# A change to a kernel

A Trainium2 kernel in Tile. Each change is traced through the code before it is run; then its result is given, and at the end why.

## The inputs

From the reference program:

~~~python
D_MODEL = 2048
BATCH = 1
SEQ = 256
DEPTH = 1
CONV_CH = D_MODEL // 2
CONV_K = 31
HEAD_DIM = 128
HEADS_PER_GROUP = 4
DILATED_GROUPS = ((128, 1), (512, 4), (2048, 16))
N_GROUPS = len(DILATED_GROUPS)
N_ATTN_HEADS = HEADS_PER_GROUP * N_GROUPS
ATTN_WIDTH = N_ATTN_HEADS * HEAD_DIM
ATTN_OUT_WIDTH = HEADS_PER_GROUP * HEAD_DIM
BAND_BLOCK = 128
OFF_Q = 2 * CONV_CH
OFF_K = OFF_Q + ATTN_WIDTH
OFF_V = OFF_K + ATTN_WIDTH
OFF_G = OFF_V + ATTN_WIDTH
IN_COLS = OFF_G + 2 * D_MODEL
PEER_HEADS = 8
PEER_NKEYS = 128
PEER_EXPERTS = PEER_NKEYS * PEER_NKEYS
PEER_TOPK = 16
PEER_QDIM = 256
PEER_HALF = PEER_QDIM // 2
PEER_CHUNK = 128
EPS = 1e-6
kernel_name = "hybrid_conv_dilatedattn_peer_adaln"
_drawn_inputs = setup_inputs
def setup_inputs(seed: int = 0) -> dict:
    key = jax.random.key(seed)
    ks = jax.random.split(key, 24)
    D, L = D_MODEL, DEPTH
    nrm = lambda k, shape, s: jax.random.normal(k, shape, jnp.float32) * s
    return {
        "x": nrm(ks[0], (BATCH, SEQ, D), 1.0),
        "c": nrm(ks[1], (BATCH, D), 1.0),
        "norm1_g": 1.0 + nrm(ks[2], (L, D), 0.02),
        "norm2_g": 1.0 + nrm(ks[3], (L, D), 0.02),
        "w_ada": nrm(ks[4], (L, D, 6 * D), 0.5 * D ** -0.5),
        "b_ada": nrm(ks[5], (L, 6 * D), 0.01),
        "w_in": nrm(ks[6], (L, D, IN_COLS), D ** -0.5),
        "conv_dw": nrm(ks[7], (L, CONV_K, CONV_CH), CONV_K ** -0.5),
        "conv_db": nrm(ks[8], (L, CONV_CH), 0.01),
        "conv_ln_g": 1.0 + nrm(ks[9], (L, CONV_CH), 0.02),
        "conv_ln_b": nrm(ks[10], (L, CONV_CH), 0.01),
        "w_conv_out": nrm(ks[11], (L, CONV_CH, D), CONV_CH ** -0.5),
        "b_conv_out": nrm(ks[12], (L, D), 0.01),
        "q_norm_g": 1.0 + nrm(ks[13], (L, N_ATTN_HEADS, HEAD_DIM), 0.02),
        "k_norm_g": 1.0 + nrm(ks[14], (L, N_ATTN_HEADS, HEAD_DIM), 0.02),
        "w_attn_o": nrm(ks[15], (L, ATTN_OUT_WIDTH, D), ATTN_OUT_WIDTH ** -0.5),
        "w_out": nrm(ks[16], (L, D, D), D ** -0.5),
        "peer_w_q": nrm(ks[17], (L, D, PEER_HEADS * PEER_QDIM), D ** -0.5),
        "peer_sub_keys": nrm(ks[18], (L, PEER_HEADS, 2, PEER_NKEYS, PEER_HALF), PEER_HALF ** -0.5),
        "peer_w_up": nrm(ks[19], (L, PEER_EXPERTS, D), D ** -0.5),
        "peer_w_down": nrm(ks[20], (L, PEER_EXPERTS, D), PEER_HEADS ** -0.5),
    }
def setup_inputs(seed=0):
    import zlib
    import numpy as np
    out = dict(_drawn_inputs(seed))
    spreads = {}
    factors = {'norm1_g': 8.0,
     'norm2_g': 22.509,
     'b_ada': 6.273,
     'conv_db': 35.296,
     'conv_ln_g': 25.219,
     'conv_ln_b': 52.955,
     'b_conv_out': 37.258,
     'q_norm_g': 8.0,
     'k_norm_g': 8.0}
    for name, (base, spread) in spreads.items():
        noise = np.random.default_rng([zlib.crc32(name.encode()), seed]).standard_normal(out[name].shape)
        drawn = base * np.exp(spread * noise) if base else spread * noise
        out[name] = __import__('jax').numpy.asarray(drawn.astype(out[name].dtype))
    for name, factor in factors.items():
        out[name] = (out[name] * factor).astype(out[name].dtype)
    return out
~~~

## The kernel

This version passes the check below. Parts that the changes do not touch are left out, as marked.

~~~python
from collections import deque
from contextlib import ExitStack
import concourse.bass as bass
import concourse.tile as tile
from concourse import mybir
from concourse._compat import with_exitstack
F32 = mybir.dt.float32
F32R = mybir.dt.float32r
BF = mybir.dt.bfloat16
I32 = mybir.dt.int32
U32 = mybir.dt.uint32
AF = mybir.ActivationFunctionType
OP = mybir.AluOpType
AX = mybir.AxisListType.X
PSUM = bass.MemoryType.PSUM
P = 128
T = 256
D = 2048
NK = D // P
ADA = 6 * D
CH = 1024
TAPS = 31
INC = 10752
OFF_Q, OFF_K, OFF_V, OFF_G = 2048, 3584, 5120, 6656
NH = 12
H8 = 8
TOPK = 16
EPS = 1e-6
NEG = -1e30
RATE = 0.75
EQ = 32
LA, LB = 3, 2
RAW_BUFS, HI_BUFS, LO_BUFS = (4, 3), 4, 3
class Unit:
    def __init__(self, load, halves):
        self.load = load
        self.halves = halves
        self.raw = None
        self.left = 0
        self.ring = 0
class Half:
    def __init__(self, mm, a=None, b=None, uses_raw_in="b", after=()):
        self.mm = mm
        self.a = a
        self.b = b
        self.rel = uses_raw_in
        self.after = list(after)
        self.pe = True
        self.hi = None
        self.lo = None
        self.unit = None
@with_exitstack
def layer_kernel(ctx, tc, x, c, norm1_g, norm2_g, w_ada, b_ada, w_in, conv_dw, conv_db, conv_ln_g,
# ... lines 54 to 57 left out
    def dap(t, off, ap):
        return bass.AP(tensor=t.tensor, offset=t.offset + off, ap=ap)
    consts = ctx.enter_context(tc.tile_pool(name="consts", bufs=1))
    main = ctx.enter_context(tc.tile_pool(name="main", bufs=1))
    dram = ctx.enter_context(tc.tile_pool(name="dram", bufs=1, space=bass.MemoryType.DRAM))
    x1_dram = dram.tile([P, 2, D], F32, name="x1_dram")
    def split_a(h, src):
        h.hi = main.tile([P, 1024], F32R, name="hi", tag="hi", bufs=HI_BUFS)
        nc.scalar.copy(h.hi, src)
    def split_b(h, src, eng):
        h.lo = main.tile([P, 1024], F32R, name="lo", tag="lo", bufs=LO_BUFS)
        eng.tensor_tensor(h.lo, src, h.hi.bitcast(F32), op=OP.subtract)
    turn = [0]
    def load_raw(ring=0):
        if ring == 0:
            return main.tile([P, 2048], F32, name="raw", tag="raw", bufs=RAW_BUFS[0])
        turn[0] += 1
        return wk.tile([P, 2048], F32, name="raw1", tag="c8" + "abc"[turn[0] % 3])
    def weight_unit(w_ap, mm, after=((), ()), pool_lo=(False, False)):
        u = Unit(None, [])
        def load():
            raw = load_raw()
            view = raw.rearrange("p (a b) -> p a b", a=4)
            if isinstance(w_ap, list):
                for i, ap in enumerate(w_ap):
                    part = view[32 * i:32 * (i + 1)] if ap.ap[0][1] == 32 else view[:, :, P * i:P * (i + 1)]
                    nc.sync.dma_start(part, ap)
            else:
                nc.sync.dma_start(view, w_ap)
            u.raw = raw
# ... lines 88 to 98 left out
    class Stream:
        def __init__(self):
            self.units = []
            self.halves = []
            self.loaded = 0
            self.na = self.nb = self.nm = 0
            self.tick = 0
            self.bg = [[], []]
            self.due = {}
            self.budget = 0.0
            self.rate = 1.2
            self.live = [0, 0]
        def add(self, u, load_before=0):
            self.units.insert(len(self.units) - load_before, u)
            u.left = len(u.halves)
            for h in u.halves:
                h.unit = u
                self.halves.append(h)
        def pump_loads(self):
            while self.loaded < len(self.units):
                u = self.units[self.loaded]
                if self.live[u.ring] == RAW_BUFS[u.ring]:
                    break
                self.live[u.ring] += 1
                u.load()
                self.loaded += 1
        def release(self, h):
            h.unit.left -= 1
            if h.unit.left == 0:
                self.live[h.unit.ring] -= 1
            self.pump_loads()
        def at(self, delay, fn):
            self.due.setdefault(self.tick + delay, []).append(fn)
        def spread(self, gen, q=0):
            self.bg[q].append([self.tick, gen])
        def step(self, q):
            item = self.bg[q][0]
            try:
                cost, delay = next(item[1])
            except StopIteration:
                self.bg[q].pop(0)
                return 0.0
            item[0] = self.tick + delay
            return cost
        def pop_bg(self):
            self.budget = min(self.budget + self.rate, 2 * self.rate)
            for q in (1, 0):
                while self.bg[q] and self.budget > 0 and self.bg[q][0][0] <= self.tick:
                    self.budget -= self.step(q)
        def finish(self, gen=None):
            for q in (0, 1):
                while self.bg[q] and (gen is None or any(i[1] is gen for i in self.bg[q])):
                    self.step(q)
        def run(self, upto=None):
            n = len(self.halves)
            end = n if upto is None else upto
            self.pump_loads()
            while self.nm < end:
                s = self.nm
                while self.na < min(s + LA + 1, n):
                    h = self.halves[self.na]
                    self.na += 1
                    if h.a:
                        h.a(h)
                        if h.rel == "a":
                            self.release(h)
                    while self.nb < self.na - (LA - LB):
                        self.emit_b()
                while self.nb < min(s + LB + 1, n):
                    self.emit_b()
                h = self.halves[s]
                if h.pe:
                    for fn in self.due.pop(self.tick, ()):
                        fn()
                h.mm(h)
                if h.rel == "m":
                    self.release(h)
                self.nm += 1
                if h.pe:
                    self.tick += 1
                for fn in reversed(h.after):
                    self.due.setdefault(self.tick, []).insert(0, fn)
                if h.pe:
                    self.pop_bg()
        def emit_b(self):
            h = self.halves[self.nb]
            self.nb += 1
            if h.b:
                h.b(h)
                if h.rel == "b":
                    self.release(h)
        def flush(self):
            while self.due:
                for fn in self.due.pop(min(self.due)):
                    fn()
    st = Stream()
    T2 = {}
    p1 = ExitStack()
    pc1 = p1.enter_context(tc.tile_pool(name="pc1", bufs=1))
    wk = p1.enter_context(tc.tile_pool(name="wk", bufs=1))
    stage = pc1.tile([P, P], F32, name="stage")
    stage2 = pc1.tile([80, P], F32, name="stage2")
    dwrow = [wk.tile([P, 512], F32, name="dwrow", tag=tag) for tag in ("yc", "bc")]
    def rows(t, off, n):
        return dap(t, off, [[P, n], [1, P]])
    def rows_perm(t, off):
        return dap(t, off, [[32, 16], [512, 4], [1, 32]])
    stage0 = pc1.tile([16, P], F32, name="stage0")
    nc.scalar.dma_start(stage0, rows(c, 0, 16))
    ident = consts.tile([P, P], F32, name="ident")
    ij = pc1.tile([P, P], I32, name="ij")
    nc.gpsimd.iota(ij, pattern=[[1, P]], base=0, channel_multiplier=-1)
    nc.vector.tensor_scalar(ident, ij, 0.0, None, op0=OP.is_equal)
    ones = consts.tile([P, P], F32, name="ones")
    nc.vector.memset(ones, 1.0)
    eps_col = consts.tile([P, 1], F32, name="eps_col")
# ... lines 215 to 223 left out
    big16 = main.tile([P, 2, D], F32, name="xin", tag="big16")
    h1 = {}
    ps0 = ExitStack()
    psz = ps0.enter_context(tc.tile_pool(name="psz0", bufs=1, space=PSUM))
    def zt(shape, name):
        return psz.tile(shape, F32, name=name, tag="z", bufs=4)
    def tt_(shape, name):
        return psz.tile(shape, F32, name=name, tag="t", bufs=4)
    cols = consts.tile([P, 112], F32, name="cols")
    cols2 = consts.tile([P, 80], F32, name="cols2")
    sc = consts.tile([P, NK], F32, name="silu_c")
    b1 = pc1.tile([P, 16], F32, name="b1")
    A1 = pc1.tile([P, NK], F32, name="A1")
    B1 = pc1.tile([P, NK], F32, name="B1")
    A2 = consts.tile([P, NK], F32, name="A2")
    B2 = consts.tile([P, NK], F32, name="B2")
    def ada_ap(col, k0):
        return dap(w_ada, k0 * P * ADA + col, [[ADA, P], [P * ADA, 4], [1, 512]])
    def ada_unit(col, k0, state, done=None, fast=True, late=False):
        u = Unit(None, [])
        u.ring = int(fast)
        def load():
            u.raw = load_raw(u.ring)
            nc.sync.dma_start(u.raw.rearrange("p (a b) -> p a b", a=4), ada_ap(col, k0))
        def mm(h):
            if k0 == 0:
                state["acc"] = (T2["pool"] if late else wk).tile([P, 2 if fast else 1, 512], F32, name="acc", tag="acc", bufs=2)
            for kk in range(4):
                k = k0 + kk
                src = u.raw[:, kk * 512:(kk + 1) * 512]
                acc = state["acc"][:, k % 2 if fast else 0]
                if fast:
                    if k < 2:
                        nc.vector.tensor_scalar(acc, src, sc[:, k:k + 1], None, op0=OP.mult)
                    else:
                        nc.vector.scalar_tensor_tensor(acc, src, sc[:, k:k + 1], acc, op0=OP.mult, op1=OP.add)
                elif k < 1:
                    nc.scalar.activation(acc, src, AF.Copy, scale=sc[:, k:k + 1])
                else:
                    nc.scalar.activation(src, src, AF.Copy, scale=sc[:, k:k + 1])
                    nc.gpsimd.tensor_tensor(acc, acc, src, op=OP.add)
            if fast and k0 == NK - 4:
                both = state["acc"]
                nc.vector.tensor_tensor(both[:, 0], both[:, 0], both[:, 1], op=OP.add)
        u.load = load
        u.halves = [Half(mm=mm, uses_raw_in="m", after=[done] if done else ())]
        h = u.halves[0]
        h.pe = False
        if not fast:
            h.a, h.mm, h.rel = mm, lambda h: None, "a"
        return u
    def col_sums(ps, acc, at, perm_cols=False):
        for j in range(4):
            nc.tensor.matmul(ps[:, at + j:at + j + 1], lhsT=acc[:, 0, j * P:(j + 1) * P], rhs=ones[:, 0:1],
                             start=True, stop=True)
    ssq = pc1.tile([P, 2], F32, name="ssq")
    rstd = pc1.tile([P, 2], F32, name="rstd")
    def rms1():
        junk = main.tile([P, 2, D], F32, name="junk", tag="hT_hi")
        for t in range(2):
            nc.scalar.activation(junk[:, t], big16[:, t], AF.Square, accum_out=ssq[:, t:t + 1])
        h1["hi"] = main.tile([P, NK, T], F32R, name="h1hi", tag="hT_hi")
        h1["lo"] = main.tile([P, NK, T], F32R, name="h1lo", tag="hT_lo")
        nc.scalar.activation(rstd, ssq, AF.Sqrt, scale=1.0 / D, bias=eps_col)
        nc.vector.reciprocal(rstd, rstd)
        for t in range(2):
            nc.vector.tensor_scalar(big16[:, t], big16[:, t], rstd[:, t:t + 1], None, op0=OP.mult)
    def h_chunk(src, k0, n, A, B, hi, lo, col_of):
        for k in range(k0, k0 + n, 2):
            pt = tt_([P, 2, T], "pt")
            for kk in range(2):
                for t in range(2):
                    nc.tensor.transpose(pt[:, kk, t * P:(t + 1) * P], col_of(src, t, k + kk), ident)
            for kk in range(2):
                q = k + kk
                tmp = wk.tile([P, 512], F32, name="htmp", tag="t2k", bufs=4)
                nc.scalar.activation(hi[:, q, :], pt[:, kk, :], AF.Identity, scale=A[:, q:q + 1], bias=B[:, q:q + 1])
                nc.vector.tensor_scalar(tmp[:, :T], pt[:, kk, :], A[:, q:q + 1], B[:, q:q + 1], op0=OP.mult, op1=OP.add)
                nc.vector.tensor_tensor(lo[:, q, :], tmp[:, :T], hi[:, q, :].bitcast(F32), op=OP.subtract)
    accs = {}
    def start_chunk(ch):
        ps = tt_([P, 8], "adaps")
        col_sums(ps, accs["s", ch]["acc"], 0)
        col_sums(ps, accs["h", ch]["acc"], 4)
        sl = slice(4 * ch, 4 * ch + 4)
        nc.vector.tensor_tensor(A1[:, sl], ps[:, 0:4], b1[:, sl], op=OP.add)
        nc.vector.tensor_tensor(A1[:, sl], A1[:, sl], cols[:, 16 + 4 * ch:20 + 4 * ch], op=OP.mult)
        nc.vector.tensor_tensor(B1[:, sl], ps[:, 4:8], cols[:, 32 + 4 * ch:36 + 4 * ch], op=OP.add)
        h_chunk(big16, 4 * ch, 4, A1, B1, h1["hi"], h1["lo"], lambda s, t, k: s[:, t, k * P:(k + 1) * P])
    def w_ap(w, ncols, k0, col):
        return dap(w, k0 * P * ncols + col, [[ncols, P], [P * ncols, 4], [1, 512]])
    def block_units(w, ncols, nk, col, act_hi, act_lo, done, ap=None, pool_lo=(False, False)):
        cell = {}
        units = []
        for k0 in range(0, nk, 4):
            def mm(n, hi, lo, k0=k0):
                if "ps" not in cell:
                    cell["ps"] = [zt([P, 512], "z") for _ in range(2)]
                for kk in range(2):
                    k = k0 + 2 * n + kk
                    first, last = k == 0, k == nk - 1
                    for t in range(2):
                        z = cell["ps"][t]
                        ah, al = act_hi(k, t), act_lo(k, t)
                        nc.tensor.matmul(z, lhsT=ah, rhs=hi[:, kk], start=first, stop=False)
                        nc.tensor.matmul(z, lhsT=ah, rhs=lo[:, kk], start=False, stop=False)
                        nc.tensor.matmul(z, lhsT=al, rhs=hi[:, kk], start=False, stop=last)
            after = ((), [lambda: done(cell["ps"])] if (done and k0 + 4 == nk) else ())
            units.append(weight_unit(ap(k0, col) if ap else w_ap(w, ncols, k0, col), mm, after, pool_lo))
        return units
    h_hi = lambda k, t: h1["hi"][:, k, t * P:(t + 1) * P]
    h_lo = lambda k, t: h1["lo"][:, k, t * P:(t + 1) * P]
    def in_block(col, done, **kw):
        return block_units(w_in, INC, NK, col, h_hi, h_lo, done, **kw)
    uT = wk.tile([P, 8, 30 + T], F32, name="uT", tag="uT")
    nc.gpsimd.memset(uT[:, :, 0:30], 0.0)
    def t2k(name, bufs=4):
        return wk.tile([P, 512], F32, name=name, tag="t2k", bufs=bufs)
    sg = {}
    def glu_gate(j):
        def done(z):
            for t in range(2):
                sg[j, t] = t2k("sg")
                nc.scalar.activation(sg[j, t], z[t], AF.Sigmoid)
        return done
    def glu(j):
        def done(z):
            for t in range(2):
                u = sg[j, t]
                nc.vector.tensor_tensor(u, z[t], u, op=OP.mult)
            def tr():
                for t in range(2):
                    pt = tt_([P, 4, P], "pu")
                    for i in range(4):
                        nc.tensor.transpose(pt[:, i, :], sg[j, t][:, i * P:(i + 1) * P], ident)
                    nc.scalar.copy(uT[:, 4 * j:4 * j + 4, 30 + t * P:30 + (t + 1) * P], pt)
                st.at(1, lambda: st.spread(conv(j)))
            st.at(2, tr)
        return done
    pq = ExitStack()
    pqp = pq.enter_context(tc.tile_pool(name="pq", bufs=1))
    vv = pqp.tile([P, 2, NH * P], F32, name="vv")
    qk = {(w, b): pqp.tile([P, 2 * 512], F32, name=f"{w}{b}") for w in "qk" for b in range(3)}
    oT = {}
    def head_T(w, h):
        return qk[w, h // 4].rearrange("p (h t) -> p h t", h=4)[:, h % 4]
    def qk_done(w, b, gcol):
        z = qk[w, b].rearrange("p (t c) -> p t c", t=2)
        qn = []
        for t in range(2):
            sq = t2k("sq")
            ss = pc1.tile([P, 4], F32, name="ss", tag="ss", bufs=4)
# ... lines 376 to 383 left out
        def tr():
            for t in range(2):
                pt = tt_([P, 4, P], "pqk")
                for i in range(4):
                    nc.tensor.transpose(pt[:, i, :], qn[t][:, i * P:(i + 1) * P], ident)
                g = cols2[:, gcol + 4 * b:gcol + 4 * b + 4]
                nc.vector.tensor_tensor(qk[w, b].rearrange("p (h t) -> p h t", h=4)[:, :, t * P:(t + 1) * P], pt,
                                        g[:, :, None].to_broadcast([P, 4, P]), op=OP.mult)
        st.at(2, tr)
    def part_unit(dst, col, ch, done=None, pool_lo=(True, True)):
        cell = {}
        def mm(n, hi, lo):
            if n == 0:
                cell["ps"] = [tt_([P, 512], "zv") for _ in range(2)]
            for t in range(2):
                z = cell["ps"][t]
                for kk in range(2):
                    k = 4 * ch + 2 * n + kk
                    nc.tensor.matmul(z, lhsT=h_hi(k, t), rhs=hi[:, kk], start=n == 0 and kk == 0, stop=False)
                    nc.tensor.matmul(z, lhsT=h_hi(k, t), rhs=lo[:, kk], start=False, stop=False)
                    nc.tensor.matmul(z, lhsT=h_lo(k, t), rhs=hi[:, kk], start=False, stop=n == 1 and kk == 1)
        def part_done():
            for t in range(2):
                if ch == 0:
                    nc.scalar.copy(dst[t], cell["ps"][t])
                else:
                    nc.vector.tensor_tensor(dst[t], cell["ps"][t], dst[t], op=OP.add)
            if done and ch == 3:
                done()
        return weight_unit(w_ap(w_in, INC, 4 * ch, col), mm, ((), [part_done]), pool_lo)
    def qk_unit(w, b, ch):
        col = OFF_Q if w == "q" else OFF_K
        return part_unit([qk[w, b][:, t * 512:(t + 1) * 512] for t in range(2)], col + b * 512, ch,
                         lambda: qk_done(w, b, 0 if w == "q" else 12))
    def v_unit(b, ch):
        return part_unit([vv[:, t, b * 512:(b + 1) * 512] for t in range(2)], OFF_V + b * 512, ch)
    first = [(CH, glu_gate(0)), (0, glu(0))]
    blocks = {col: in_block(col, done, pool_lo=(True, True)) for col, done in first}
    def ada_start(ch):
        s_state, h_state = {}, {}
        accs["s", ch], accs["h", ch] = s_state, h_state
        us = [ada_unit(D + ch * 512, k0, s_state) for k0 in range(0, NK, 4)]
        us += [ada_unit(ch * 512, k0, h_state) for k0 in range(0, NK, 4)]
        last = us[-1].halves[0]
        last.mm = lambda h, old=last.mm: (old(h), start_chunk(ch))
        return us
# ... lines 430 to 434 left out
    for ch in range(4):
# ... lines 436 to 439 left out
        ws = [ks[0], vs[0], ks[1], vs[1], ks[2], vs[2], qs[0], gs[0], qs[1], gs[1], qs[2]]
        for n, w in enumerate(ws):
            st.add(w, 3 if n == 0 else 0)
            m = len(ws) - 1
# ... lines 444 to 461 left out
    def small_1():
        pst = tt_([P, 112], "pst")
        nc.tensor.transpose(pst, stage[0:112, :], ident[0:112, 0:112])
        nc.vector.tensor_copy(cols, pst)
        nc.vector.tensor_scalar(b1, cols[:, 48:64], 1.0, None, op0=OP.add)
    dw = pc1.tile([P, 8, TAPS], F32, name="dw")
    masks = pc1.tile([P, 3, T], F32, name="masks")
    def small_2():
# ... lines 470 to 477 left out
        dist = wk.tile([P, T], I32, name="dist", tag="t2k", bufs=4)
        dmod = wk.tile([P, T], I32, name="dmod", tag="t2k", bufs=4)
        caus = wk.tile([P, T], F32, name="caus", tag="t2k", bufs=4)
# ... lines 481 to 490 left out
    gate_col = [consts.tile([P, NK], F32, name=f"gate_col{i}") for i in range(2)]
    def ada_rest(col, done, late=False):
        state = {}
        us = [ada_unit(col, k0, state, fast=False, late=late) for k0 in range(0, NK, 4)]
        us[-1].halves[0].after.append(lambda: st.at(3 if late else 5, lambda: done(state["acc"])))
        return us
    def gate_done(which, ch):
        def done(acc):
            ps = T2["ps"].tile([P, 8], F32, name="gateps2", tag="m", bufs=2) if which else tt_([P, 8], "gateps")
            col_sums(ps, acc, 0)
            nc.vector.tensor_tensor(gate_col[which][:, 4 * ch:4 * ch + 4], ps[:, 0:4],
                                    gate_b[which][:, 4 * ch:4 * ch + 4], op=OP.add)
        return done
    def mod2_done(dst, bias_at, ch):
        rows32 = slice(32 * ch, 32 * ch + 32)
        def done(acc):
            ps = tt_([P, NK], "mod2ps")
            for j in range(NK):
                nc.tensor.matmul(ps[rows32, j:j + 1], lhsT=acc[:, 0, 32 * j:32 * j + 32], rhs=ones[:, 0:1],
                                 start=True, stop=True)
            nc.vector.tensor_tensor(dst[rows32, :], ps[rows32, :], cols[rows32, bias_at:bias_at + 16], op=OP.add)
        return done
# ... lines 513 to 522 left out
    def add_units(us, ada_rate=0.0):
        for u in us:
            st.add(u)
            ada_turn[0] += ada_rate
            while ada_turn[0] >= 1.0 and ada_list:
                ada_turn[0] -= 1.0
                st.add(ada_list.pop())
    u2 = {}
    def conv(part):
        if part == 0:
            u2["uc"] = wk.tile([P, 8, T], F32, name="uc", tag="c8a")
# ... lines 534 to 543 left out
    def layer_norm():
        uc = u2["uc"]
        uf = uc.rearrange("p c t -> p (c t)")
        mean = wk.tile([P, T], F32, name="mean", tag="ln", bufs=2)
        ps = tt_([P, T], "lnps")
# ... lines 549 to 552 left out
        sq = wk.tile([P, 8, T], F32, name="sqc", tag="c8b")
        nc.scalar.activation(sq.rearrange("p c t -> p (c t)"), uf, AF.Square)
        yield 2.8, 3
        ps = tt_([P, T], "lnps")
        for i in range(8):
            nc.tensor.matmul(ps, lhsT=ones, rhs=sq[:, i], start=i == 0, stop=i == 7)
        rs = wk.tile([P, T], F32, name="rs", tag="ln", bufs=2)
        nc.scalar.activation(rs, ps, AF.Sqrt, scale=1.0 / CH, bias=eps_col)
# ... lines 561 to 565 left out
        u2["hi"] = wk.tile([P, 8, T], F32R, name="u2hi", tag="c8c")
        nc.scalar.copy(u2["hi"].rearrange("p c t -> p (c t)"), uf)
        yield 0.0, 1
        u2["lo"] = wk.tile([P, 8, T], F32R, name="u2lo", tag="c8b")
        nc.vector.tensor_tensor(u2["lo"], uc, u2["hi"].bitcast(F32), op=OP.subtract)
        yield 2.2, 0
    def attention():
        oT["t"] = wk.tile([P, 2, 4, T], F32R, name="oT", tag="c8c")
        oT_hi, oT_lo = oT["t"][:, 0], oT["t"][:, 1]
        for s in range(4):
            for t in range(2):
# ... lines 577 to 590 left out
                at = wk.tile([P, 2048], F32, name="att", tag="c8b")
                S = at[:, 0:3 * kw].rearrange("p (g k) -> p g k", g=3)
                col = pc1.tile([P, 4], F32, name="acol", tag="acol", bufs=2)
# ... lines 594 to 604 left out
                for i0 in range(0, n, 4):
                    m = min(4, n - i0)
                    pt = tt_([P, 4, P], "patt")
                    for i in range(m):
# ... lines 609 to 621 left out
    def gate_b_done(n):
        def done(z):
            if n == 0:
                merged["t"] = main.tile([P, 2, D], F32, name="merged", tag="big16")
            for t in range(2):
                nc.scalar.activation(merged["t"][:, t, n * 512:(n + 1) * 512], z[t], AF.Sigmoid)
        return done
    def attn_o_done(n):
        def done(z):
            for t in range(2):
                m = merged["t"][:, t, n * 512:(n + 1) * 512]
                nc.vector.tensor_tensor(m, z[t], m, op=OP.mult)
            if n == 3:
                st.spread(layer_norm())
        return done
    sga = {}
    def gate_a_done(n):
        def done(z):
            for t in range(2):
                sga[n, t] = t2k("sga")
                nc.scalar.activation(sga[n, t], z[t], AF.Sigmoid)
        return done
    bias_bc = []
    def load_bias(n):
        bias_bc.append(wk.tile([P, 512], F32, name="bc", tag="bc"))
        nc.gpsimd.dma_start(bias_bc[-1], dap(b_conv_out, n * 512, [[0, P], [1, 512]]))
    mT = {}
    def conv_out_done(n):
        def done(z):
# ... lines 651 to 655 left out
            for t in range(2):
                m = merged["t"][:, t, n * 512:(n + 1) * 512]
                tmp = wk.tile([P, 512], F32, name="yc", tag="yc")
# ... lines 659 to 661 left out
            def tr():
                for k in range(4 * n, 4 * n + 4, 2):
                    pt = tt_([P, 2, T], "pm")
                    for kk in range(2):
                        for t in range(2):
                            nc.tensor.transpose(pt[:, kk, t * P:(t + 1) * P],
                                                merged["t"][:, t, (k + kk) * P:(k + kk + 1) * P], ident)
                    nc.scalar.copy(mT["hi"][:, k:k + 2, :], pt)
                    nc.vector.tensor_tensor(mT["lo"][:, k:k + 2, :], pt, mT["hi"][:, k:k + 2, :].bitcast(F32),
                                            op=OP.subtract)
                if n == 3:
                    load_x1()
# ... lines 674 to 677 left out
    def open_pm():
        pq.close()
        pmp = pm.enter_context(tc.tile_pool(name="pm", bufs=1))
        mT["hi"] = pmp.tile([P, NK, T], F32R, name="mThi")
        mT["lo"] = pmp.tile([P, NK, T], F32R, name="mTlo")
    def row_bcast(dst, col, tmp_of, ps_of):
        for k0 in range(0, NK, 4):
            ps = ps_of()
            tmp = tmp_of()
            for i in range(4):
                nc.vector.tensor_scalar(tmp[:, i * P:(i + 1) * P], ident, col[:, k0 + i:k0 + i + 1], None, op0=OP.mult)
            nc.tensor.matmul(ps, lhsT=ones, rhs=tmp, start=True, stop=True)
            nc.scalar.copy(dst[:, k0 * P:(k0 + 4) * P], ps)
            yield 0.6, 1
    ssq2 = pc1.tile([P, 2, 4], F32, name="ssq2")
    def load_x1():
        x1c["t"] = main.tile([P, 2, D], F32, name="x1", tag="big16")
        for t in range(2):
            nc.gpsimd.dma_start(x1c["t"][:, t], x[0, t * P:(t + 1) * P, :])
    def out_ap(k0, n):
        return [dap(w_out, k0 * P * D + 512 * i + P * n, [[D, P], [P * D, 4], [1, P]]) for i in range(4)]
    def out_done(n):
        view = lambda v: v.rearrange("p (i j l) -> p j i l", i=4, j=4)
        of_row = lambda v: v.rearrange("p (i n j l) -> p n j i l", i=4, n=4, j=4)[:, n]
        def done(z):
            og = []
            for t in range(2):
# ... lines 705 to 708 left out
                junk = wk.tile([P, 512], F32, name="junk2", tag="yc")
# ... lines 710 to 712 left out
            if n == 0:
                for i in range(2):
                    x1c[i] = wk.tile([P, 8, T], F32, name="x1T", tag="c8" + "bc"[i])
            def tr():
                for m in range(2):
                    pt = tt_([P, 2, T], "px")
                    for kk in range(2):
                        for t in range(2):
                            nc.tensor.transpose(pt[:, kk, t * P:(t + 1) * P],
                                                og[t][:, (2 * m + kk) * P:(2 * m + kk + 1) * P], ident)
                    at = 4 * (n % 2) + 2 * m
                    nc.scalar.copy(x1c[n // 2][:, at:at + 2, :], pt)
# ... lines 725 to 758 left out
    def h2_start():
        nc.vector.tensor_scalar(A2, A2, 1.0, None, op0=OP.add)
        nc.vector.tensor_tensor(A2, A2, cols[:, 64:80], op=OP.mult)
    def h2():
        r2 = pc1.tile([P, 2], F32, name="r2")
# ... lines 764 to 767 left out
        diag = wk.tile([P, T], F32, name="diag", tag="ln", bufs=2)
# ... lines 769 to 772 left out
        rr = wk.tile([P, T], F32, name="rrow", tag="ln", bufs=2)
        nc.scalar.copy(rr, pr)
        qh["hi"] = main.tile([P, NK, T], F32R, name="h2hi", tag="hT_hi")
        qh["lo"] = main.tile([P, NK, T], F32R, name="h2lo", tag="hT_lo")
        def chunks(q):
            tmp = t2k("h2t").rearrange("p (c t) -> p c t", c=2)
            for c in range(2):
                nc.vector.scalar_tensor_tensor(tmp[:, c], x1c[(q + c) // 8][:, (q + c) % 8, :], A2[:, q + c:q + c + 1], rr,
                                               op0=OP.mult, op1=OP.mult)
            for c in range(2):
                nc.scalar.activation(qh["hi"][:, q + c, :], tmp[:, c], AF.Identity, bias=B2[:, q + c:q + c + 1])
            for c in range(2):
                nc.vector.scalar_tensor_tensor(qh["lo"][:, q + c, :], tmp[:, c], B2[:, q + c:q + c + 1],
                                               qh["hi"][:, q + c, :].bitcast(F32), op0=OP.add, op1=OP.subtract)
# ... lines 787 to 792 left out
        T2["ps"] = p2.enter_context(tc.tile_pool(name="psq", bufs=1, space=PSUM))
        T2["psy"] = p2.enter_context(tc.tile_pool(name="psy", bufs=1, space=PSUM))
        def rest():
            pm.close()
            p1.close()
            open_p2()
        st.at(6, rest)
    def open_p2():
        pool = p2.enter_context(tc.tile_pool(name="p2", bufs=1))
        T2["pool"] = pool
        CB[:] = [pool.tile([P, EQ * T], F32, name=f"C{i}") for i in range(2)]
# ... lines 804 to 807 left out
        it = pool.tile([P, P, 8], BF, name="iota_rep")
        nc.gpsimd.iota(it, pattern=[[1, P], [0, 8]], base=0, channel_multiplier=0, allow_small_or_imprecise_dtypes=True)
        T2["iota"] = it
        T2["e1T"] = pool.tile([P, T], BF, name="e1T")
        T2["e2T"] = pool.tile([P, T], BF, name="e2T")
        T2["gp"] = pool.tile([P, 3, T], BF, name="gp")
    def keys_t():
        for a0 in range(0, 16, 4):
            pt = T2["ps"].tile([P, 4, P], F32, name="kt", tag="m", bufs=2)
            for a in range(4):
                nc.tensor.transpose(pt[:, a, :], T2["keys"][:, (a0 + a) * P:(a0 + a + 1) * P], ident)
            nc.scalar.copy(T2["keysT"][:, a0 * P:(a0 + 4) * P], pt)
    def q_units(n):
        cell = {}
        units = []
        for j0 in range(0, NK, 4):
            def mm(half, hi, lo, j0=j0):
                if "ps" not in cell:
                    cell["ps"] = [T2["ps"].tile([P, 2, T], F32, name="qp", tag="qp", bufs=2) if n % 2 == 0 else
                                  T2["psy"].tile([P, 2, T], F32, name="qp", tag=f"y{i}0") for i in range(2)]
                for kk in range(2):
                    j = j0 + 2 * half + kk
                    for a in range(4):
                        z = cell["ps"][a // 2][:, a % 2, :]
                        wh, wl = hi[:, kk, a * P:(a + 1) * P], lo[:, kk, a * P:(a + 1) * P]
                        nc.tensor.matmul(z, lhsT=wh, rhs=qh["hi"][:, j, :], start=j == 0 and a % 2 == 0, stop=False,
                                         skip_group_check=True)
                        nc.tensor.matmul(z, lhsT=wh, rhs=qh["lo"][:, j, :], start=False, stop=False,
                                         skip_group_check=True)
                        nc.tensor.matmul(z, lhsT=wl, rhs=qh["hi"][:, j, :], start=False, stop=j == NK - 1,
                                         skip_group_check=True)
            aps = [dap(peer_w_q, (512 * i + 32 * j0) * D + n * 512, [[D, 32], [32 * D, 4], [1, 512]])
                   for i in range(4)]
            after = ((), [lambda: q_done(n, cell["ps"])] if j0 == NK - 4 else ())
            units.append(weight_unit(aps, mm, after))
        return units
    def q_done(n, ps):
# ... lines 845 to 850 left out
        def scores():
            for t in range(2):
                pt = T2["ps"].tile([P, 4, P], F32, name="sps", tag="m", bufs=2)
                for a in range(4):
                    nc.tensor.matmul(pt[:, a, :], lhsT=qpT[:, 4 * n + a, t * P:(t + 1) * P],
                                     rhs=T2["keysT"][:, (4 * n + a) * P:(4 * n + a + 1) * P], start=True, stop=True)
                nc.scalar.copy(scr[:, t * 2048 + n * 512:t * 2048 + (n + 1) * 512], pt.rearrange("p a n -> p (a n)"))
            st.spread(topk_keys(n))
            if n == 3:
                st.spread(topk_gen)
        st.at(3, scores)
    def top16(rows_, cost):
        for n in (0, 8):
            for vals, idx, src in rows_:
                nc.vector.max(vals[:, n:n + 8], src)
            for vals, idx, src in rows_:
                nc.vector.max_index(idx[:, n:n + 8], vals[:, n:n + 8], src)
            yield 4 * cost, 0
            if n == 0:
                for vals, idx, src in rows_:
                    nc.vector.match_replace(out=src, in_to_replace=vals[:, 0:8], in_values=src, imm_value=NEG)
    tk = {}
    def topk_keys(n):
        scr = T2["scr"]
        for t in range(2):
            if n == 0:
                both = T2["pool"].tile([P, 1, 512], F32, name="vals", tag="acc", bufs=2)[:, 0]
                tk["vals", t] = both[:, 0:256].rearrange("p (g a) -> p g a", a=TOPK)
                tk["idx", t] = both[:, 256:512].bitcast(U32).rearrange("p (g a) -> p g a", a=TOPK)
            vals, idx = tk["vals", t], tk["idx", t]
            s = scr[:, t * 2048:(t + 1) * 2048]
            for a in range(4 * n, 4 * n + 4, 2):
                yield from top16([(vals[:, b], idx[:, b], s[:, b * P:(b + 1) * P]) for b in (a, a + 1)], 0.26)
    def topk():
        scr = T2["scr"]
        small, big = (T2["pool"].tile([P, 768], F32, name=f"small{i}", tag="ohg", bufs=2) for i in range(2))
# ... lines 887 to 897 left out
        for t in range(2):
# ... lines 899 to 929 left out
            pt = T2["ps"].tile([P, 3, P], F32, name="eT", tag="m", bufs=2)
# ... lines 931 to 944 left out
    C = {}
    CB = []
    def up_unit(q, r, pool_lo):
        e1 = q * EQ + r
        u = Unit(None, [])
        cell = {}
        def load():
            u.raw = load_raw()
            for g in range(4):
                nc.sync.dma_start(u.raw[:, g * 512:(g + 1) * 512],
                                  dap(peer_w_up, (e1 * P + g * 32) * D, [[512, 4], [D, 32], [1, 512]]))
        u.load = load
        for n in range(2):
            h = Half(mm=None, uses_raw_in="a")
            def a(h, n=n):
                wt = T2["pool"].tile([P, 8, 4, 32], F32, name="wt", tag="wt", bufs=2)
                nc.vector.transpose(wt.rearrange("p j g a -> p g j a"),
                                    u.raw.rearrange("p (g j a) -> p g j a", g=4, a=32)[:, :, n * 8:(n + 1) * 8, :])
                cell[n] = wt.rearrange("p j g a -> p (j g a)")
                split_a(h, cell[n])
            def b(h, n=n):
                split_b(h, cell[n], nc.gpsimd if pool_lo(r, n) else nc.vector)
            def mm(h, n=n):
                if n == 0 and r % 2 == 0:
                    C["ps"] = T2["ps"].tile([P, 2, T], F32, name="aps", tag="qp", bufs=2)
                z = C["ps"][:, r % 2, :]
                hi, lo = (v.rearrange("p (j e) -> p j e", j=8) for v in (h.hi, h.lo))
                for jj in range(8):
                    j = 8 * n + jj
                    nc.tensor.matmul(z, lhsT=hi[:, jj], rhs=qh["hi"][:, j, :], start=j == 0, stop=False)
                    nc.tensor.matmul(z, lhsT=hi[:, jj], rhs=qh["lo"][:, j, :], start=False, stop=False)
                    nc.tensor.matmul(z, lhsT=lo[:, jj], rhs=qh["hi"][:, j, :], start=False, stop=j == NK - 1)
            h.a, h.b, h.mm = a, b, mm
            if n == 1 and r % 2 == 1:
                h.after = [lambda: up_done(q, r - 1, C["ps"])]
            u.halves.append(h)
        return u
    NT = 8
    late = []
    def c_row(q, r, n=1):
        if q < 3:
            return CB[q % 2][:, r * T:(r + n) * T]
        return CB[1].rearrange("p (b e t) -> p e b t", e=EQ, t=NT)[:, r:r + n]
    def up_done(q, r, ps):
# ... lines 989 to 991 left out
        if q == 1:
            if r == 0:
                C["H"] = main.tile([P, 16, T], F32, name="H", tag="big16")
            h = C["H"][:, r % 16:r % 16 + 2].rearrange("p r t -> p (r t)")
            weigh(r - 14)
        else:
            h = T2["pool"].tile([P, 768], F32, name="hrow", tag="ohg", bufs=2)[:, 0:512]
# ... lines 999 to 1001 left out
        def times():
            c = c_row(q, r, 2)
            nc.vector.tensor_tensor(c, c, h, op=OP.mult)
# ... lines 1005 to 1007 left out
    def weigh(upto):
        while late and late[0][0] < upto:
            late.pop(0)[1]()
    def weigh_some():
        while late:
            weigh(late[0][0] + 2)
            yield 0.6, 0
    def gate_c(p):
        nb = T // NT
        state = {}
        def build(b):
            ts = slice(b * NT, (b + 1) * NT)
            o2 = T2["pool"].tile([P, P, NT], BF, name="oh2", tag="oh2", bufs=2)
            nc.vector.tensor_tensor(o2, T2["iota"], T2["e2T"][:, None, ts].to_broadcast([P, P, NT]), op=OP.is_equal)
            o1 = T2["pool"].tile([P, 2 * EQ, NT], BF, name="oh1", tag="oh1", bufs=1)
            nc.vector.tensor_tensor(o1, T2["iota"][:, 2 * p * EQ:2 * (p + 1) * EQ, :],
                                    T2["e1T"][:, None, ts].to_broadcast([P, 2 * EQ, NT]), op=OP.is_equal)
            og = T2["pool"].tile([P, 3, 2 * EQ, NT], BF, name="ohg", tag="ohg", bufs=2)
            nc.vector.tensor_tensor(og, o1[:, None].to_broadcast([P, 3, 2 * EQ, NT]),
                                    T2["gp"][:, :, None, ts].to_broadcast([P, 3, 2 * EQ, NT]), op=OP.mult)
            state["o", b] = o2, og
        def product(b):
            o2, og = state.pop(("o", b))
            ps = T2["ps"].tile([P, 2 * EQ, NT], F32, name="gps", tag="m", bufs=2)
            for t in range(NT):
                for i in range(3):
                    nc.tensor.matmul(ps[:, :, t], lhsT=o2[:, :, t], rhs=og[:, i, :, t], start=i == 0, stop=i == 2)
            state["p", b] = ps
        def apply(b):
            ps = state.pop(("p", b))
            cv = CB[0].rearrange("p (e t) -> p e t", e=EQ)[:, :, b * NT:(b + 1) * NT]
            nc.vector.tensor_tensor(cv, ps[:, 0:EQ], cv, op=OP.mult)
            if p == 0:
                cv = CB[1].rearrange("p (e t) -> p e t", e=EQ)[:, :, b * NT:(b + 1) * NT]
            else:
                cv = CB[1][:, b * T:(b + 1) * T].rearrange("p (e t) -> p e t", e=EQ)
            nc.scalar.copy(cv, ps[:, EQ:2 * EQ])
        for b in range(nb + 2):
            if 0 <= b - 2 < nb:
                apply(b - 2)
            if b < nb:
                build(b)
            if 0 <= b - 1 < nb:
                product(b - 1)
            yield
    gates = [gate_c(p) for p in range(2)]
    def gate_step(p):
        next(gates[p], None)
    def finish_gate(p):
        for _ in gates[p]:
            pass
    Y = {}
    def row_views(v, q, rr):
        if q < 3:
            return v, c_row(q, rr)
        return v.rearrange("p (b t) -> p b t", t=NT), c_row(q, rr)[:, 0]
    def down_unit(q, d, r):
        u = Unit(None, [])
        e1 = q * EQ + r
        def load():
            u.raw = load_raw()
            nc.sync.dma_start(u.raw.rearrange("p (e n) -> p e n", e=2),
                              dap(peer_w_down, e1 * P * D + d * 1024, [[D, P], [P * D, 2], [1, 1024]]))
        u.load = load
        for n in range(2):
            rr = r + n
            h = Half(mm=None)
            def a(h, rr=rr, n=n):
                if rr == 0 and d == 0:
                    if q % 2 == 0:
                        finish_gate(q // 2)
                    else:
                        weigh(EQ)
                split_a(h, u.raw[:, n * 1024:(n + 1) * 1024])
            def b(h, rr=rr, n=n):
                h.ch = T2["pool"].tile([P, T], F32R, name="cch", tag="cch", bufs=3)
                nc.scalar.copy(*row_views(h.ch, q, rr))
                split_b(h, u.raw[:, n * 1024:(n + 1) * 1024], nc.gpsimd if d == 1 and (q == 1 or n == 0) else nc.vector)
                h.cl = T2["pool"].tile([P, T], F32R, name="ccl", tag="ccl", bufs=3)
                cl, row = row_views(h.cl, q, rr)
                ch, _ = row_views(h.ch.bitcast(F32), q, rr)
                nc.vector.tensor_tensor(cl, row, ch, op=OP.subtract)
            def mm(h, rr=rr):
                if rr == 0:
                    Y["ps"] = [[T2["psy"].tile([P, 512], F32, name=f"y{t}{c}", tag=f"y{t}{c}") for c in range(2)]
                               for t in range(2)]
                first, last = rr == 0, rr == EQ - 1
                for t in range(2):
                    z = Y["ps"][t]
                    ch, cl = h.ch[:, t * P:(t + 1) * P], h.cl[:, t * P:(t + 1) * P]
                    cols_ = lambda w, c: w[:, c * 512:(c + 1) * 512]
                    for c in range(2):
                        nc.tensor.matmul(z[c], lhsT=ch, rhs=cols_(h.hi, c), start=first, stop=False)
                        nc.tensor.matmul(z[c], lhsT=ch, rhs=cols_(h.lo, c), start=False, stop=False)
                    for c in range(2):
                        nc.tensor.matmul(z[c], lhsT=cl, rhs=cols_(h.hi, c), start=False, stop=last)
            h.a, h.b, h.mm = a, b, mm
            if rr == EQ - 1:
                h.after = [lambda: y_done(q, d, Y["ps"])]
            u.halves.append(h)
        return u
    def y_done(q, d, ps):
        if q == 0 and d == 0:
            weigh(EQ)
            Y["acc"] = main.tile([P, 2, D], F32, name="y", tag="big16")
        for t in range(2):
            for c in range(2):
                cs = slice(d * 1024 + c * 512, d * 1024 + (c + 1) * 512)
                y = Y["acc"][:, t, cs]
                if q == 0:
                    nc.scalar.copy(y, ps[t][c])
                elif q < 3:
                    nc.vector.tensor_tensor(y, ps[t][c], y, op=OP.add)
                else:
                    fin = T2["pool"].tile([P, 1024], F32, name="fin", tag="wt", bufs=2)[:, 0:512]
                    nc.vector.tensor_tensor(fin, ps[t][c], Y["g2"][:, cs], op=OP.mult)
                    nc.vector.tensor_tensor(fin, fin, y, op=OP.add)
                    nc.sync.dma_start(out[0, t * P:(t + 1) * P, cs], fin)
    def final_prep():
        x1 = main.tile([P, 2, D], F32, name="x1b", tag="hT_hi")
        nc.gpsimd.dma_start(x1, x1_dram)
        Y["g2"] = main.tile([P, 2, D], F32, name="g2bc", tag="hT_lo")[:, 0]
        tmp_of = lambda: T2["pool"].tile([P, 1024], F32, name="rb", tag="wt", bufs=2)[:, 0:512]
        ps_of = lambda: T2["ps"].tile([P, 512], F32, name="rbp", tag="m", bufs=2)
        yield from row_bcast(Y["g2"], gate_col[1], tmp_of, ps_of)
        Y["x1"] = x1
        yield 0.0, 4
    def final_mix(d):
        for t in range(2):
            cs = slice(d * 1024, (d + 1) * 1024)
            y = Y["acc"][:, t, cs]
            nc.vector.tensor_tensor(y, y, Y["g2"][:, cs], op=OP.mult)
            yv = y.rearrange("p (i j l) -> p i j l", i=2, j=NK)
            nc.vector.tensor_tensor(yv, yv, Y["x1"][:, t].rearrange("p (j i l) -> p i j l", i=4, j=NK)[:, 2 * d:2 * d + 2],
                                    op=OP.add)
            yield 2.2, 0
    assert not ada_list
    for n in range(4):
        add_units(q_units(n))
    mark_up = len(st.halves)
    busy = lambda r, n: True
    some = lambda r, n: n == 1 and r % 2 == 1
    add_units([up_unit(0, r, busy) for r in range(EQ)])
    mark_up1 = len(st.halves)
    nsolo = 18
    solo = [up_unit(1, r, busy) for r in range(nsolo)]
    for u in solo:
        for h in u.halves:
            h.after.append(lambda: gate_step(0))
    solo[-1].halves[-1].after.append(lambda: st.spread(weigh_some()))
    add_units(solo)
    marks = []
    ada_turn[0] = 0.0
    ada_list[:] = [u for ch in range(4) for u in ada_rest(5 * D + ch * 512, gate_done(1, ch), late=True)][::-1]
    for q in range(4):
        if q < 3:
            ups = [up_unit(q + 1, r, some) for r in range(nsolo if q == 0 else 0, EQ)]
        else:
            ups = []
        downs = [down_unit(q, 0, r) for r in range(0, EQ, 2)]
        nu, nd = len(ups), len(downs)
        seq = sorted([((i + 0.5) / nu, 0, i) for i in range(nu)] + [((i + 0.5) / nd, 1, i) for i in range(nd)])
        for _, kind, i in seq:
            add_units([downs[i] if kind else ups[i]], 0.25)
        assert q < 1 or not ada_list
        m1 = len(st.halves)
        downs = [down_unit(q, 1, r) for r in range(0, EQ, 2)]
        if q == 1:
            for u in downs:
                for h in u.halves:
                    h.after.append(lambda: gate_step(1))
        add_units(downs)
        marks.append((m1, len(st.halves)))
    st.run(n_start)
    load_bias(0)
    attn_gen = attention()
    st.at(4, lambda: st.spread(attn_gen, 1))
    st.rate = 1.8
    st.run(mark_attn)
    st.finish(attn_gen)
    st.run(mark_conv)
    st.finish()
    st.rate = 1.2
    st.run(mark_out)
    st.flush()
    mT["g1"] = wk.tile([P, D], F32, name="g1bc", tag="c8a")
    st.spread(row_bcast(mT["g1"], gate_col[0], lambda: t2k("rb"), lambda: tt_([P, 512], "rbp")))
    st.run(mark_h2)
    st.flush()
    st.finish()
    h2_start()
    h2()
    st.run(mark_up)
    st.rate = 1.7
    st.flush()
    st.run(mark_up1)
    st.flush()
    st.finish(topk_gen)
    for q in range(4):
        st.run(marks[q][0])
        if q < 3:
            st.flush()
        if q == 2:
            st.spread(final_prep())
            st.spread(final_mix(0))
        if q == 3:
            st.spread(final_mix(1))
        st.run(marks[q][1])
        st.rate = 1.2
    st.flush()
    p2.close()
_INS = ['x', 'c', 'norm1_g', 'norm2_g', 'w_ada', 'b_ada', 'w_in', 'conv_dw', 'conv_db', 'conv_ln_g',
        'conv_ln_b', 'w_conv_out', 'b_conv_out', 'q_norm_g', 'k_norm_g', 'w_attn_o', 'w_out',
        'peer_w_q', 'peer_sub_keys', 'peer_w_up', 'peer_w_down']
_OUTS = [((1, T, D), 'float32')]
def kernel(**inputs):
    import numpy as _np
    import concourse.bacc as _bacc
    import concourse.tile as _tile
    from concourse import mybir as _mybir
    from concourse.bass_utils import run_bass_kernel_spmd as _run
    nc = _bacc.Bacc("TRN2", target_bir_lowering=False, num_devices=1)
    arrays, args = {}, []
    for name in _INS:
        a = _np.ascontiguousarray(inputs[name])
        arrays[f"in_{name}_dram"] = a
        args.append(nc.dram_tensor(f"in_{name}_dram", a.shape, _mybir.dt.from_np(a.dtype), kind="ExternalInput").ap())
    for i, (shape, dtype) in enumerate(_OUTS):
        dt = _mybir.dt.from_np(_np.dtype(dtype))
        args.append(nc.dram_tensor(f"out_{i}_dram", shape, dt, kind="ExternalOutput").ap())
# ... lines 1238 to 1243 left out
~~~

## The check

Each version is built for the chip and then run in the instruction-level simulator with its race detector on. The run must end, and the outputs must be finite and agree with the reference within bounds. A version can fail by a data race, a semaphore race, a deadlock, NaN or inf, wrong values, a read of memory that it has not written, or a refusal by the build. The simulator fills memory that was never written with NaN and refuses most reads of bytes that still belong to an earlier tile. Tile gives a tile its slot at its first write; tiles of one tag take their slots in the order in which the code first writes them, while other ready work may be reordered; a deadlock over slots is found when the kernel is built.

## Change 1, to the kernel above

~~~diff
--- before.py
+++ after.py
@@ -155,6 +155,8 @@
             self.pump_loads()
             while self.nm < end:
                 s = self.nm
+                while self.nb < min(s + LB + 1, self.na):
+                    self.emit_b()
                 while self.na < min(s + LA + 1, n):
                     h = self.halves[self.na]
                     self.na += 1
@@ -1089,8 +1091,12 @@
                 nc.vector.tensor_tensor(cl, row, ch, op=OP.subtract)
             def mm(h, rr=rr):
                 if rr == 0:
-                    Y["ps"] = [[T2["psy"].tile([P, 512], F32, name=f"y{t}{c}", tag=f"y{t}{c}") for c in range(2)]
-                               for t in range(2)]
+                    if d == 0 or q == 1:
+                        Y["ps"] = [[T2["psy"].tile([P, 512], F32, name=f"y{t}{c}", tag=f"y{t}{c}") for c in range(2)]
+                                   for t in range(2)]
+                    else:
+                        Y["ps"] = [[T2["ps"].tile([P, 512], F32, name=f"z{t}{c}", tag=tag, bufs=2) for c in range(2)]
+                                   for t, tag in enumerate(("qp", "m"))]
                 first, last = rr == 0, rr == EQ - 1
                 for t in range(2):
                     z = Y["ps"][t]
@@ -1114,8 +1120,10 @@
             for c in range(2):
                 cs = slice(d * 1024 + c * 512, d * 1024 + (c + 1) * 512)
                 y = Y["acc"][:, t, cs]
-                if q == 0:
+                if q == 0 and c == 0:
                     nc.scalar.copy(y, ps[t][c])
+                elif q == 0:
+                    nc.vector.tensor_copy(y, ps[t][c])
                 elif q < 3:
                     nc.vector.tensor_tensor(y, ps[t][c], y, op=OP.add)
                 else:
@@ -1146,7 +1154,7 @@
         add_units(q_units(n))
     mark_up = len(st.halves)
     busy = lambda r, n: True
-    some = lambda r, n: n == 1 and r % 2 == 1
+    some = lambda r, n: False
     add_units([up_unit(0, r, busy) for r in range(EQ)])
     mark_up1 = len(st.halves)
     nsolo = 18
@@ -1166,7 +1174,7 @@
             ups = []
         downs = [down_unit(q, 0, r) for r in range(0, EQ, 2)]
         nu, nd = len(ups), len(downs)
-        seq = sorted([((i + 0.5) / nu, 0, i) for i in range(nu)] + [((i + 0.5) / nd, 1, i) for i in range(nd)])
+        seq = sorted([((i + 0.5) / nu, 0, i) for i in range(nu)] + [((i + (0.5 if q == 0 else 0)) / nd, 1, i) for i in range(nd)])
         for _, kind, i in seq:
             add_units([downs[i] if kind else ups[i]], 0.25)
         assert q < 1 or not ada_list
@@ -1204,14 +1212,12 @@
     st.flush()
     st.finish(topk_gen)
     for q in range(4):
+        if q == 3:
+            for gen in (final_prep(), final_mix(0), final_mix(1)):
+                st.spread(gen)
         st.run(marks[q][0])
         if q < 3:
             st.flush()
-        if q == 2:
-            st.spread(final_prep())
-            st.spread(final_mix(0))
-        if q == 3:
-            st.spread(final_mix(1))
         st.run(marks[q][1])
         st.rate = 1.2
     st.flush()
~~~

### Trace

1. The diff, hunk by hunk.
 - `run`: a loop at the head of each trip emits pending `b` parts, up to `min(s + LB + 1, self.na)`, before the next `a`. It touches the order of tags `hi`, `lo`, `wt`, `cch`, `ccl`, `raw`.
 - `down_unit.mm`: for d == 1 and q in 0, 2, 3, the four accumulators move from psy tags `y{t}{c}` to `T2["ps"]` tags `qp` and `m`, two slots each.
 - `y_done`: for q == 0 and c == 1 the evacuation moves from ACT to DVE.
 - `some` becomes constantly False, so those `lo` subtractions go to DVE.
 - `seq`: for q >= 1 the down keys become `i / nd`.
 - `final_prep` and both `final_mix` generators are spread at the start of q == 3.

2. Does the early `emit_b` break any slot rotation? At the first trip na = 0, so the new loop does nothing. Then come a0, a1, b0, a2, b1, a3, b2, as before. At trip s the loop starts with na = s+3 and nb = s+2. It emits b(s+2), giving nb = s+3; then a(s+3) gives na = s+4, and the inner test `nb < na - 1` is false. Only the order of b(s+2) and a(s+3) has swapped.
 `lo` (3 slots) for s+2 takes the slot of s-1, whose mm was emitted in the trip before. `hi` (4 slots) for s+3 likewise takes that of s-1. `wt` (2 slots) for s+3 replaces that of s+1, whose `b` is long emitted. `cch` and `ccl` (3 slots) follow `lo`. At the tail, na = n caps both loops. Can a `b` run before its own `a`? The bound `self.na` forbids it.

3. Loads: a release inside b(s+2) now calls `pump_loads` before a(s+3). `self.live[u.ring] == RAW_BUFS[u.ring]` still gates it, and the load order remains that of `units`. A freed raw tile has had its last reader emitted. No load bypasses the count.

4. Are the PSUM tiles legal? A `[P, 512]` F32 tile is 2048 bytes per partition, one bank. `qp` and `m` already hold `[P, 2, T]` and `[P, 4, P]`, also 2048 bytes, with bufs=2. The total stays at four banks in psq and four in psy, eight in all. Each z tile has its own bank, and the first matmul has `start=first` at rr = 0; the Trainium skill's PSUM page says such a matmul clears the written-bits of its whole bank in the quadrants written, so separate banks keep the four groups apart.

5. Who else uses `qp` and `m` while z tiles live? This could be a slot cycle: both slots of each tag are held from rr = 0 until `y_done`.
 - q = 0, d = 1: the 14 remaining ups (r = 18..31) lie before m1, and `st.flush()` drains `up_done`. `gate_done(1, ch)` takes `m`, but its ada units enter only with rate 0.25 in the d = 0 list, and its `st.at(3, ...)` is drained by the same flush. Gate 0 ended in `finish_gate(0)` at the first down.
 - q = 1, d = 1: `gate_step(1)` allocates `gps` from `m`, but `d == 0 or q == 1` keeps this phase on psy.
 - q = 2, d = 1: gate 1 is exhausted by `finish_gate(1)` before down(2,0,0), and ups of quarter 3 precede the flush.
 - q = 3, d = 1: only `final_prep`'s `rbp` competes; step 9 counts it.

6. `Y["ps"]` is read late by `lambda: y_done(q, d, Y["ps"])`. With downs now first in q >= 1, could the next rr = 0 rebind it first? After a half's mm, tick is raised and `y_done` is inserted at that tick; the next PE half executes `self.due.pop(self.tick, ())` before `h.mm(h)`. So y_done(0,1) precedes mm of down(1,0,0), y_done(1,1) precedes down(2,0,0), and y_done(2,1) precedes down(3,0,0). An ada half has `h.pe = False` and a no-op mm. The binding is still the old one when read.

7. The sharp question: the reordering brings `finish_gate(1)` forward. For q = 2 the keys are down 0 at 0 and up 0 at 0.0156, so down(2,0,0) is the first half, index m. Its `a` is emitted at s = m-3, where the q = 1, d = 1 half is rr = 29. Gate steps run so far belong to halves 0..28 minus those not yet popped: the step of rr = 28 waits in `due`, so b = 0..27 are done and rows up to 25 of `CB[1]` overwritten. `finish_gate` now runs b = 28..33, whose `apply` overwrites `CB[1][:, b * T:(b + 1) * T]` for rows 26..31.
 Were quarter 1's rows 26..31 read? `row_views(h.ch, q, rr)` and the `cl` subtraction are both in `b`. At s = m-3 the new loop has na = m and emits b(m-1), that is rr = 31, before a(m). So the last reader precedes the overwriting in program order, and Tile orders the write behind it. With the previous loop order b(m-1) would have followed a(m); hunk 1 supplies exactly this order. The later gate steps meet an exhausted generator, and `next(gates[p], None)` accepts that.

8. The other ends of this move. `CB[0]` must hold all of up(2) before gate 1 multiplies it: the ups end before m1 of q = 1 and are flushed. up_done(3, r) multiplies gates in `CB[1]`, and these are now written earlier still. For q = 1, a(down(1,0,0)) calls `weigh(EQ)`, with `late` already emptied by `y_done` of q = 0, d = 0. The last downs (key 0.9375) are followed by ups 30 and 31, flushed likewise. Part of `up_done` is left out; nothing is assumed of it beyond its printed times.

9. Final mix timing. Before the change `final_prep` began at q = 2, d = 1, where z would now hold both `m` slots. In q = 3, d = 0, psy is used. The first trip emits y_done(2,1) before `pop_bg`, so `m` and both halves of `Y["acc"]` are complete. The four broadcast chunks at cost 0.6 and delay 1 take about 4 ticks, the `yield 0.0, 4` another 4, and four mix steps at 2.2 under rate 1.2 about 8. That is about 17 ticks of the 32 halves, so `rbp` is released before z takes `m` at q = 3, d = 1, and both mixes precede y_done(3,0) and y_done(3,1). Those then form `ps*g2 + y`, as the algebra needs. `hT_hi` and `hT_lo` were last read by up(3) in q = 2, d = 0. All four chunks of `gate_col[1]` are complete in q = 1, since the assert requires `ada_list` to be empty. `rb` takes `wt`, idle after the ups.

10. Operands: `nc.vector.tensor_copy(y, ps[t][c])` reads PSUM and writes F32 SBUF, legal by the skill's PSUM page (VectorE may read PSUM). The `some` change leaves both inputs in SBUF on DVE, starting at partition 0.

11. Weighing. No slot cycle, lost row or unread accumulator was found. The riskiest access is the early overwriting of `CB[1]` rows 26..31, closed by `while self.nb < min(s + LB + 1, self.na):`. The next is z in `m`, closed by `if d == 0 or q == 1:` with the moved spreads. The forecast is that the version passes.

Verdict before the run: it passes the check (chance of passing: 90 in 100).

### Result

The version passed the check.

## Why change 1 passed

A near version deadlocked:

~~~text
DeadlockException: Deadlock detected!
Tile y_13684 (needed by I-13685, InstTensorCopy from kernel.py::1124) is waiting for a slot of tag 'big16' of pool 'main' (bufs=1); all of that tag's slots are held by H_10032.
Tile raw_13719 (needed by I-13720, InstDMACopy from kernel.py::1071) is waiting for a slot of tag 'raw' (without tag= or offset=, a tile's tag is its name) of pool 'main' (bufs=4); all of that tag's slots are held by raw_13524, raw_13549, raw_13628, raw_13640.
Tile z01_13757 (needed by I-13762, InstMatmult from kernel.py::1106) is waiting for a slot of tag 'qp' of pool 'psq' (bufs=2); all of that tag's slots are held by aps_13565, z00_13756.
[cut]
~~~

From that version to this one:

~~~diff
--- before.py
+++ after.py
@@ -1175,5 +1175,5 @@
         downs = [down_unit(q, 0, r) for r in range(0, EQ, 2)]
         nu, nd = len(ups), len(downs)
-        seq = sorted([((i + 0.5) / nu, 0, i) for i in range(nu)] + [(i / nd, 1, i) for i in range(nd)])
+        seq = sorted([((i + 0.5) / nu, 0, i) for i in range(nu)] + [((i + (0.5 if q == 0 else 0)) / nd, 1, i) for i in range(nd)])
         for _, kind, i in seq:
             add_units([downs[i] if kind else ups[i]], 0.25)
~~~

The easiest place to break is tag `big16`, one slot, in quarter 0. `H` holds it, and `y_done` for q == 0, d == 0 takes it for `y`. The printed code needs every use of `H` to come before that.

With `(i + (0.5 if q == 0 else 0)) / nd`, the last of 16 downs has key 15.5/16 = 0.969. The last of the 14 remaining ups, r = 31, has 13.5/14 = 0.964. So `up_done(1, 30)`, whose `h = C["H"][...]` names rows 14 and 15, is called before `y_done`. There `weigh(EQ)` empties what is queued in `late` before `y` is made.

The near version used `i / nd` for q = 0 as well. Its last down had key 0.9375, before r = 31. `y_done` was then due before the matmuls of r = 31, hence before `up_done(1, 30)`. `y` asked for the slot while a use of `H` was still to come, and `weigh(EQ)` could not include it. The message says so: `y_13684` waits for `big16`, held by `H_10032`. The `raw` and `qp` waits are likely consequences; `aps_13565` is likely the PSUM tile of pair 30 and 31, but the full cycle is cut.

The rule, one slot passing in written order, comes from the code (tag `big16`) and the message. For q >= 1, `y_done` makes no `big16` tile.

The trace in hindsight. The forecast was right. Step 7 closed a real risk: rows 26 to 31 of `CB[1]` are read by `b` before the earlier `finish_gate(1)`, the last of them, row 31, because of the loop in `run`. Steps 5 and 9 closed the `qp` and `m` slots. The trace did not ask why q == 0 keeps 0.5, and never followed `H` to `y` in `big16`, so the danger the near version shows stayed unchecked; step 8 only noted that `late` was emptied. The pass settles, for this build and simulator, the slot doubts in steps 2, 5 and 9 and the order in step 7. Step 8 admitted that part of `up_done` is left out. Chip behaviour is not run.

To carry over. When a change moves units in an interleaved schedule, compare the last keys of both lists, and check that every callback using a one-slot tile is called before the callback that makes the next tile of that tag, where that use would otherwise sit behind the next tile's first write on one engine or depend on it.
